# A change to a kernel

A Trainium2 kernel in Tile for eight cores. Each change is traced through the code before it is run; then its result is given, and at the end why.

## The inputs

From the reference program:

~~~python
D_MODEL = 1024
BATCH = 1
SEQ = 256
DEPTH = 2
CHUNK = 64
MEM_LEN = 256
D_MIX = D_MODEL
D_POOL = D_MIX // 4
D_SCONV = (D_MIX - D_POOL) // 2
D_CONF = D_MIX - D_POOL - D_SCONV
POOL_WINDOWS = (2, 4, 8, 16)
N_POOL_GROUPS = len(POOL_WINDOWS)
POOL_GROUP = D_POOL // N_POOL_GROUPS
SCONV_WIDTH = 3
CONF_WIDTH = 31
SPLITS = (D_POOL, D_POOL + D_SCONV, D_POOL + 2 * D_SCONV, D_POOL + 3 * D_SCONV,
          D_POOL + 3 * D_SCONV + D_CONF)
D_IN = D_POOL + 3 * D_SCONV + 2 * D_CONF
N_MEM_HEADS = 4
MEM_HEAD_DIM = D_MODEL // N_MEM_HEADS
D_FF = 2816
N_EXPERTS = 8
TOP_K = 2
D_FF_EXPERT = 3584
N_DENSE = (DEPTH + 1) // 2
N_MOE = DEPTH // 2
EPS = 1e-6
kernel_name = "hybrid_pool_sconv_conformer_moe_trunk"
_drawn_inputs = setup_float32
def setup_float32(seed: int = 0) -> dict:
    key = jax.random.key(0)
    ks = jax.random.split(key, 32)
    def nrm(k, shape, scale):
        return jax.random.normal(k, shape, dtype=jnp.float32) * scale
    def gain(k, shape):
        return 1.0 + 0.1 * jax.random.normal(k, shape, dtype=jnp.float32)
    L = DEPTH
    return {
        'x': nrm(ks[0], (BATCH, SEQ, D_MODEL), 1.0),
        'mem': nrm(ks[1], (BATCH, MEM_LEN, D_MODEL), 1.0),
        'mix_norm_g': gain(ks[2], (L, D_MODEL)),
        'w_in': nrm(ks[3], (L, D_MODEL, D_IN), D_MODEL ** -0.5),
        'pool_w': nrm(ks[4], (L, N_POOL_GROUPS, POOL_GROUP, POOL_GROUP), POOL_GROUP ** -0.5),
        'pool_scale': gain(ks[5], (L, D_POOL)),
        'sconv_w': nrm(ks[6], (L, SCONV_WIDTH, D_SCONV), SCONV_WIDTH ** -0.5),
        'conf_w': nrm(ks[7], (L, CONF_WIDTH, D_CONF), CONF_WIDTH ** -0.5),
        'conf_b': nrm(ks[8], (L, D_CONF), 0.02),
        'conf_ln_g': gain(ks[9], (L, D_CONF)),
        'conf_ln_b': nrm(ks[10], (L, D_CONF), 0.02),
        'group_norm_g': gain(ks[11], (L, D_MIX)),
        'w_out': nrm(ks[12], (L, D_MIX, D_MODEL), D_MIX ** -0.5),
        'mem_norm_g': gain(ks[13], (D_MODEL,)),
        'w_mem_kv': nrm(ks[14], (D_MODEL, 2 * D_MODEL), D_MODEL ** -0.5),
        'xattn_norm_g': gain(ks[15], (L, D_MODEL)),
        'w_q': nrm(ks[16], (L, D_MODEL, D_MODEL), D_MODEL ** -0.5),
        'w_o': nrm(ks[17], (L, D_MODEL, D_MODEL), D_MODEL ** -0.5),
        'ffn_norm_g': gain(ks[18], (L, D_MODEL)),
        'w_gu_dense': nrm(ks[19], (N_DENSE, D_MODEL, 2 * D_FF), D_MODEL ** -0.5),
        'w_down_dense': nrm(ks[20], (N_DENSE, D_FF, D_MODEL), D_FF ** -0.5),
        'w_router': nrm(ks[21], (N_MOE, D_MODEL, N_EXPERTS), D_MODEL ** -0.5),
        'w_gu_moe': nrm(ks[22], (N_MOE, N_EXPERTS, D_MODEL, 2 * D_FF_EXPERT), D_MODEL ** -0.5),
        'w_down_moe': nrm(ks[23], (N_MOE, N_EXPERTS, D_FF_EXPERT, D_MODEL), D_FF_EXPERT ** -0.5),
        'final_norm_g': gain(ks[24], (D_MODEL,)),
    }
def setup_float32(seed=0):
    import zlib
    import numpy as np
    out = dict(_drawn_inputs(seed))
    spreads = {}
    factors = {'xattn_norm_g': 2.779}
    for name, (base, spread) in spreads.items():
        noise = np.random.default_rng([zlib.crc32(name.encode()), seed]).standard_normal(out[name].shape)
        drawn = base * np.exp(spread * noise) if base else spread * noise
        out[name] = __import__('jax').numpy.asarray(drawn.astype(out[name].dtype))
    for name, factor in factors.items():
        out[name] = (out[name] * factor).astype(out[name].dtype)
    return out
def setup_inputs():
    return {k: jnp.asarray(v).astype(jnp.bfloat16) for k, v in setup_float32(0).items()}
~~~

## The kernel

This version passes the check below. Parts that the changes do not touch are left out, as marked.

~~~python
import contextlib
import numpy as np
import concourse.bass as bass
import concourse.tile as tile
from concourse import mybir
BF = mybir.dt.bfloat16
F32 = mybir.dt.float32
ACT = mybir.ActivationFunctionType
ALU = mybir.AluOpType
AX = mybir.AxisListType
G8 = [list(range(8))]
M8 = ("core_a", "core_b", "hbm")
EPS = 1e-6
D, T = 1024, 256
FF = 2816
FE = 3584
KB = 1024
WINDOW = 6
S_FEW, S_MANY = 88, 112
S_MORE = ((112, 128), (240, 16))
def input_shard_spec():
    return {
# ... lines 23 to 35 left out
NJ = 416
NCB = NJ + 128 + 128 + 256 + 2
def _consts_bf():
    ident = np.zeros((128, NJ), np.float32)
    ident[:, 160:288] = np.eye(128)
    tri = np.triu(np.ones((128, 128), np.float32), 1)
    ones = np.ones((128, 128), np.float32)
    iota = np.tile(np.arange(256, dtype=np.float32)[None, :], (128, 1))
    ind1 = np.zeros((128, 2), np.float32)
    ind1[64:96, 0] = 1.0
    ind1[0:48, 1] = 1.0
    return np.concatenate([ident, tri, ones, iota, ind1], axis=1)
def _pool_mats():
    m = np.zeros((4, 128, 2, 256), np.float32)
    for g, w in enumerate((2, 4, 8, 16)):
        a = np.zeros((256, 256), np.float32)
        for t in range(256):
            lo = max(0, t - w + 1)
            a[lo:t + 1, t] = 1.0 / min(t + 1, w)
            a[t, t] -= 1.0
        m[g] = a.reshape(2, 128, 256).transpose(1, 0, 2)
    return m
def kernel(tc, ins, outs):
# ... lines 59 to 63 left out
    ET = mybir.EngineType
    with tc.sbuf_pool(name="pp", bufs=1) as pp, tc.sbuf_pool(name="big", bufs=1) as big, \
            tc.psum_pool(name="ps", bufs=5) as psp, \
            tc.manual_schedule(engines={ET.PE, ET.Activation, ET.DVE}), contextlib.ExitStack() as stack:
        V, A, PE, P_ = nc.vector, nc.scalar, nc.tensor, nc.gpsimd
        tt, stt, ts = V.tensor_tensor, V.scalar_tensor_tensor, V.tensor_scalar
        act, mm = A.activation, PE.matmul
        def ps(shape, dt=F32, name="ps"):
            return psp.tile(shape, dt, name=name, tag="ps", bufs=5)
        def pl_(shape, dt=F32, name="pl"):
            return psp.tile(shape, dt, name=name, tag="lg", bufs=2)
        class Region:
            def __init__(self, base, size):
                self.base, self.size, self.cur = base, size, 0
            def reset(self, cur=0):
                self.cur = cur
            def __call__(self, shape, dt, name):
                n = int(np.prod(shape[1:])) * (4 if dt == F32 else 2)
                n = (n + 31) // 32 * 32
                assert self.cur + n <= self.size, (name, self.cur, n, self.size)
                t = big.tile(shape, dt, name=name, offset=self.base + self.cur)
                self.cur += n
                return t
        RA = Region(0, 80 * KB)
        RD = Region(112 * KB, 40 * KB)
        W = Region(152 * KB, 16 * KB)
        A.preload_act_table_set("natural_log_exp_and_others")
        CB = pp.tile([128, NCB - NJ], BF, name="CB")
        IDT = pp.tile([128, NJ], BF, name="IDT")
        CF = pp.tile([128, 2], F32, name="CF")
        V.memset(CF[:, 0:1], EPS)
        V.memset(CF[:, 1:2], -float(np.log(16.0)))
        ident, tri, ones = IDT[:, 160:288], CB[:, 0:128], CB[:, 128:256]
        iota, ind1 = CB[:, 256:512], CB[0:96, 512:514]
# ... lines 98 to 100 left out
        wmp = psp.tile([128, 512], F32, name="wmp", tag="wm", bufs=1)
        def warm(n, w=None):
            w = CB[:, 0:512] if w is None else w
            for _ in range(n):
                mm(wmp[:], w[:, 0:128], w, start=True, stop=True)
        bulk = []
        win = [WINDOW]
        def wrow(dst, src):
            i = nc.sync.dma_start(dst, src)
            if len(bulk) >= WINDOW + 8:
                tc.add_manual_dep(i.ins, bulk[-win[0]].ins.name,
                                  mybir.DependencyInfo(mybir.DependencyClass.Sync, mybir.DependencyReason.DATA),
                                  reason="bounds the bytes queued ahead of an exchange")
            bulk.append(i)
# ... lines 115 to 118 left out
        VR = RA([64, 128], BF, "VR")
        VA = RA([8, 128], BF, "VA")
        CW = RA([62, 384], BF, "CW")
        CFB = [R([1, 384], BF, f"CFB{l}") for l, R in ((0, RA), (1, RD))]
# ... lines 123 to 127 left out
        xalls = [pp.tile([128, 8, 288], BF, name=f"xall{i}") for i in range(2)]
        for t in xalls:
            V.memset(t[:, :, 0:32], 0.0)
        rx0 = pp.tile([128, 8, 256], BF, name="rx0")
        rx1 = pp.tile([128, 8, 256], BF, name="rx1")
        S8s = [pp.tile([128, 8, 2], F32, name=f"S8{i}") for i in range(2)]
        S16 = pp.tile([128, 8, 4], F32, name="S16")
        yc_all = pp.tile([128, 8, 96], BF, name="yc_all")
# ... lines 136 to 143 left out
        def vrow(key, ap, n, c0=0, w=128, eng=None, at=None):
            r = nrow[0] if at is None else at
            (eng or P_).dma_start(VR[r:r + n, c0:c0 + w], ap)
            if at is None:
                rows[key] = r
                nrow[0] += n
# ... lines 150 to 163 left out
        def load_wc(l, R):
            w = ins["w_in"][l, :, :].rearrange("(k p) c -> p k c", p=128)
            Wc[l] = []
            for k2 in range(4):
                t = R([128, 2, 768], BF, f"wc{l}{k2}")
                if l == 0:
                    wrow(t[:], w[:, 2 * k2:2 * k2 + 2, 1408:2176])
                else:
                    for i in range(2):
                        wrow(t[:, i, :], w[:, 2 * k2 + i, 1408:2176])
                Wc[l].append(t)
        def load_wab(l, R):
            w = ins["w_in"][l, :, :].rearrange("(k p) c -> p k c", p=128)
            Wab[l] = R([128, 8, 144], BF, f"wab{l}")
            for i, base in enumerate((256, 640, 1024)):
                wrow(Wab[l][:, :, 48 * i:48 * i + 48], w[:, :, bass.ds(sp_pid * 48 + base, 48)])
            Wp[l] = R([128, 8, 64], BF, f"wp{l}")
            wrow(Wp[l][:], w[:, :, bass.ds((sp_pid // 2) * 64, 64)])
            PW[l] = R([64, 32], BF, f"pw{l}")
            wrow(PW[l][:], ins["pool_w"][l, 0, :, :])
        def load_out(l, R):
            wo = ins["w_out"][l, :, :]
            Woc[l] = R([128, 3, 128], BF, f"woc{l}")
            wrow(Woc[l][:], wo[640:1024, :].rearrange("(k p) c -> p k c", p=128))
            Woab[l] = R([96, 8, 128], BF, f"woab{l}")
            wrow(Woab[l][0:48, :, :], wo[256:640, :].rearrange("(r p) c -> p r c", p=48))
            wrow(Woab[l][64:96, :, :], wo[0:256, :].rearrange("(r p) c -> p r c", p=32))
        def load_attn(l, R):
            Wq[l] = R([128, 8, 256], BF, f"wq{l}")
            for k in range(0, 8, 2):
                wrow(Wq[l][:, k:k + 2, :], ins["w_q"][l, k * 128:(k + 2) * 128, :].rearrange("(k p) c -> p k c", p=128))
            Wo[l] = R([128, 8, 128], BF, f"wo{l}")
            for k in range(0, 8, 4):
                wrow(Wo[l][:, k:k + 4, :], ins["w_o"][l, k * 128:(k + 4) * 128, :].rearrange("(k p) c -> p k c", p=128))
# ... lines 198 to 200 left out
        dv_half = V.snap(dv_pid % 2)
# ... lines 202 to 211 left out
        PM = RD([128, 2, 256], BF, "PM")
# ... lines 213 to 239 left out
        wrt = pp.tile([128, 8, 9], BF, name="wrt")
# ... lines 241 to 245 left out
        GW, DW = {}, {}
        SLOT = {0: 5, 1: 6, 2: 0, 3: 1, 4: 2, 5: 3, 6: 4}
        def load_gu(j):
            t = big.tile([128, 2, 8, 512], BF, name=f"gw{j}", offset=SLOT[j] * 16 * KB)
            for b in range(2):
                for k in range(8):
                    wrow(t[:, b, k, :], wgu[:, k, b * FE + j * 512:b * FE + (j + 1) * 512])
            GW[j] = t
        def load_dn(j):
            t = big.tile([128, 4, D], BF, name=f"dw{j}", offset=(112 + 8 * j) * KB)
            for i in range(4):
                for h in range(2):
                    wrow(t[:, i, h * 512:(h + 1) * 512], wdn[:, 4 * j + i, h * 512:(h + 1) * 512])
            DW[j] = t
        win[0] = WINDOW
        load_gu(0)
        load_gu(1)
        def rsqrt(dst, src, n):
            act(dst, src, ACT.Ln, bias=epsc[0:src.shape[0], :], scale=1.0 / n)
            act(dst, dst, ACT.Exp, scale=-0.5)
        def sigmoid_of(dst, src):
            act(dst, src, ACT.Exp, scale=-1.0)
            act(dst, dst, ACT.Ln, bias=1.0)
            act(dst, dst, ACT.Exp, scale=-1.0)
        def send(dst, src, pat, a2a=False):
            sem = sems.pop(0)
            inc = cc.remote_dma_broadcast_einops(dst, src, remote_sem=sem, **{"rearrange" if a2a else "repeat": pat})
            return sem, inc, dst
        def recv(*tokens):
            for sem, inc, dst in tokens:
                cc.wait_inc(sem, inc, acquire=[dst])
        def rms_stats(src, o):
            ss = pp.tile([128, 2], F32, name="ss", bufs=2)
            act(o[:, 0, :], src[:, 0, :], ACT.Square, accum_out=ss[:, 0:1])
            stt(o[:, 1, :], src[:, 1, :], 1.0, src[:, 1, :], ALU.mult, ALU.mult, accum_out=ss[:, 1:2])
            rr = pp.tile([128, 2], F32, name="rr", bufs=2)
            rsqrt(rr[:], ss[:], D)
            return rr
        def transpose_gain(src, dst_fn, gfn, k2, both=True):
            p = ps([128, 2, 256], BF)
            for kk in range(2):
                for n in range(2):
                    k = 2 * k2 + kk
                    PE.transpose(p[:, kk, n * 128:(n + 1) * 128], src[:, n, k * 128:(k + 1) * 128], ident)
            ts(dst_fn(2 * k2), p[:, 0, :], gfn(2 * k2), None, ALU.mult)
            if both:
                act(dst_fn(2 * k2 + 1), p[:, 1, :], ACT.Copy, scale=gfn(2 * k2 + 1))
            else:
                ts(dst_fn(2 * k2 + 1), p[:, 1, :], gfn(2 * k2 + 1), None, ALU.mult)
        VT = pp.tile([128, 64], F32, name="VT")
        def vec(key, i=0, n=1):
            return VT[:, rows[key] + i:rows[key] + i + n]
        warm(6, wz[:])
        rr0 = rms_stats(xt, xn)
        g0 = pp.tile([128, 8], F32, name="g0")
# ... lines 301 to 316 left out
        xres = pp.tile([128, T], F32, name="xres")
        xgp = pp.tile([128, T], F32, name="xgp")
        def late_small():
            p = ps([128, 64], BF)
            PE.transpose(p[:], VR[:], IDT[0:64, 160:224])
            V.tensor_copy(VT[:], p[:])
            p = ps([128, 256], BF)
            for n in range(2):
                PE.transpose(p[:, n * 128:(n + 1) * 128], xres0[:, n, :], ident)
            A.copy(xres[:], p[:])
        KT = RD([128, 2, 256], BF, "KT")
        Vm = RD([128, 2, 256], BF, "Vm")
        def mem_pieces():
            mn = big.tile([128, D], BF, name="mn", offset=0)
            mT = big.tile([128, 8, 256], BF, name="mT", offset=4 * KB)
            ms = pp.tile([128, 2], F32, name="ms")
            rm = pp.tile([128, 2], F32, name="rm")
            kp, vp = [None], [None]
            def stats(n):
                act(mn[:], memt[:, n, :], ACT.Square, accum_out=ms[:, n:n + 1])
            def tr(k2):
                transpose_gain(memt, lambda k: mT[:, k, :], lambda k: vec("memg", k), k2, False)
            def k_mm(j):
                if j == 0:
                    kp[0] = ps([128, 2, 256])
                for k in range(8):
                    mm(kp[0][:, j, :], wkv[:, k, j * 128:(j + 1) * 128], mT[:, k, :], start=(k == 0), stop=(k == 7))
            def k_out():
                rsqrt(rm[:], ms[:], D)
                p = ps([128, 256])
                row_of(p, hilo(rm[:], 2), 128)
                r = pp.tile([128, 256], F32, name="rmr", tag="me")
                A.copy(r[:], p[:])
                for j in range(2):
                    tt(KT[:, j, :], kp[0][:, j, :], r[:], ALU.mult)
            def v_mm(j):
                p = ps([128, 256])
                for k in range(8):
                    mm(p[:], mT[:, k, j * 128:(j + 1) * 128], wkv[:, k, 256:512], start=(k == 0), stop=(k == 7))
                act(Vm[:, j, :], p[:], ACT.Copy, scale=rm[:, j:j + 1])
            return stats, tr, k_mm, k_out, v_mm
        nx = [0]
        def prep_x(gv):
            ts(xgp[:], xres[:], gv, None, ALU.mult)
        def send_x(dp, gv, wn=7):
            xall, S8 = xalls[nx[0] % 2], S8s[nx[0] % 2]
            nx[0] += 1
            xg = pp.tile([128, T], BF, name="xg", tag="xg")
# ... lines 365 to 367 left out
            sq = pp.tile([128, 2, 256], BF, name="sq", tag="dgs")[:, 0, :]
# ... lines 369 to 373 left out
            s1 = pp.tile([128, 2], F32, name="s1")
# ... lines 375 to 378 left out
        def s_sum(S8):
            ss = pp.tile([128, 2], F32, name="ssum2", bufs=2)
            V.tensor_reduce(ss[:], S8[:].rearrange("p r n -> p n r"), AX.X, ALU.add)
            return ss
        def hilo(c, n):
            h = pp.tile([128, 2, 4], BF, name="hl", bufs=2)
            V.tensor_copy(h[:, 0, 0:n], c)
            tt(h[:, 1, 0:n], c, h[:, 0, 0:n], ALU.subtract)
            return h[:, :, 0:n]
        def row_of(p, h, M):
            n = h.shape[2]
            for v in range(2):
                for i in range(n):
                    mm(p[:, i * 128:(i + 1) * 128], h[:, v, i:i + 1].broadcast_to([128, M]), ident,
                       start=(v == 0 and i == 0), stop=(v == 1), skip_group_check=True)
        def r_tok(S8):
            rt = pp.tile([128, 2], F32, name="rt", bufs=2)
            rsqrt(rt[:], s_sum(S8)[:], D)
            return rt
        def mixer(l, h, S8, gnext, mem=None):
# ... lines 399 to 402 left out
            def zmm(z, base, k, ct, **kw):
                mm(z[:, ct, 0:62], wc[k // 2][:, k % 2, base + ct * 128:base + (ct + 1) * 128], h[:, k, bass.ds(pe_win, 62)], **kw)
# ... lines 405 to 415 left out
            def zsm(i, k0=0, k1=8):
                if k0 == 0:
                    zs[i] = ps([48, 256], name=f"zs{i}")
                for k in range(k0, k1):
                    mm(zs[i][:], wab[:, k, 48 * i:48 * i + 48], h[:, k, 32:288], start=(k == 0), stop=(k == 7))
# ... lines 421 to 424 left out
            gm = pp.tile([48, 2, 256], F32, name="gm", tag="me")
# ... lines 426 to 468 left out
            def taps(k0, k1):
                win = bass.AP(tensor=hc[:].tensor, offset=hc[:].offset + k0, ap=[hc[:].ap[0], [1, k1 - k0], [62, 3], [1, 32]])
                tt(prod[:, k0:k1, :, :], win, cwx[l][:, k0:k1, :, :], ALU.mult)
            def up_mm():
                for n in range(2):
                    for k in range(8):
                        mm(up[:, n, :], h[:, k, 32 + 128 * n:160 + 128 * n], wp[:, k, :], start=(k == 0), stop=(k == 7))
            def conv(k0, k1):
                if k0 == 0:
                    for ct in range(3):
                        mm(cp[:, ct, :], CFB[l][0:1, ct * 128:(ct + 1) * 128], ones[0:1, 0:32], start=(ct == 0), stop=False, skip_group_check=True)
                for k in range(k0, k1):
                    mm(cp[:], ident, prod[:, k, :, :], start=False, stop=(k == 30), skip_group_check=True)
            KS = ((0, 11), (11, 21), (21, 31))
# ... lines 483 to 510 left out
            def pool_mm():
                for n in range(2):
                    mm(pl[:], ut[:, n, :], PM[:, n, :], start=(n == 0), stop=(n == 1))
# ... lines 514 to 534 left out
            def colsum(i):
                for j in range(3):
                    for ct in range(3):
                        mm(vp[:, i, j, :], ones, cq[:, ct, :], start=(ct == 0), stop=(ct == 2))
# ... lines 539 to 543 left out
            def scale_yab():
                ts(yab[:], yraw[:], vec("gnab", l)[0:96, :], None, ALU.mult)
                return send(rx0[0:96, :, :], yab[:], "R p f -> S p R f")
            def norm_c():
                tt(cs[:], cs[:], rs_[:], ALU.mult)
                tt(cs[:], cs[:], b3(vec("lnb", 3 * l, 3)), ALU.add)
                ts(s2g[:], cs[:], -44.0, None, ALU.max)
            def group_stats():
                p = ps([128, 2, 2])
                for n in range(2):
                    mm(p[:, n, :], ysq[:, n * 128:(n + 1) * 128], ind1, start=True, stop=True)
                s2 = W([128, 2, 2], F32, "s2")
                for i, m in enumerate((256, 384)):
                    ts(s2[:, i, :], p[:, :, i], 1.0 / m, None, ALU.mult)
                return send(S16[:], s2[:].rearrange("p a b -> p (a b)"), "R p f -> S p R f")
            def scale_out():
                for ct in range(3):
                    ts(Woc[l][:, ct, :], Woc[l][:, ct, :], vec("gnc", 3 * l + ct), None, ALU.mult)
                prep_x(gnext)
# ... lines 563 to 596 left out
            colsum(1)
            rsqrt(rs_[:], vp[:, 1, :, :], 384)
            ycb = W([128, 3, 32], BF, "ycb")
            tt(ycb[:], cs[:], rs_[:], ALU.mult)
            recv(tab)
            if l:
                recv(tS)
            tyc = send(yc_all[:], ycb[:].rearrange("p a b -> p (a b)"), "R p f -> S p R f")
            if mem:
                mem[2](0)
            pa = ps([128, 2, 256])
            for i, (lo, hi) in enumerate(((64, 96), (0, 48))):
                for r in range(8):
                    mm(pa[:, i, :], Woab[l][lo:hi, r, :], rx0[lo:hi, r, :], start=(r == 0 and i == 0), stop=(r == 7), skip_group_check=True)
            if not l:
                recv(tS)
            sab = W([128, 4], F32, "sab")
            V.tensor_reduce(sab[:], S16[:].rearrange("p r n -> p n r"), AX.X, ALU.add)
            rsqrt(sab[:], sab[:], 1)
            p2 = ps([128, 512])
            row_of(p2, hilo(sab[:], 4), 128)
            rab = pp.tile([128, 2, 256], F32, name="rab", tag="me")
            rbb = pp.tile([128, 2, 256], BF, name="rbb", tag="dgs")
            for i in range(2):
                A.copy(rab[:, i, :], p2[:, i * 256:(i + 1) * 256])
                tt(rbb[:, i, :], pa[:, i, :], rab[:, i, :], ALU.mult)
            if mem:
                mem[0](0)
            recv(tyc)
            ycv = yc_all[:].rearrange("p r (c t) -> p r c t", c=3)
            dp = pl_([128, 256], name="dp")
            for i in range(2):
                mm(dp[:], ident, rbb[:, i, :], start=(i == 0), stop=False, skip_group_check=True)
            for ct in range(3):
                mm(dp[:].rearrange("p (r t) -> p r t", r=8), Woc[l][:, ct, :], ycv[:, :, ct, :], start=False, stop=(ct == 2), skip_group_check=True)
            return dp
        def attention(l, xall, S8, gnext, mid=None):
            qp = [ps([128, 128]) for _ in range(2)]
            qT = W([128, 2, 128], BF, "qT")
            for j in range(2):
                for k in range(8):
                    mm(qp[j][:], Wq[l][:, k, j * 128:(j + 1) * 128], xall[:, k, bass.ds(pe_half + 32, 128)], start=(k == 0), stop=(k == 7))
            V.tensor_copy(qT[:, 0, :], qp[0][:])
            A.copy(qT[:, 1, :], qp[1][:])
            ss = s_sum(S8)
            rsc = W([128, 1], F32, "rsc")
            V.tensor_copy(rsc[:], ss[:, bass.ds(dv_half, 1)])
            act(rsc[:], rsc[:], ACT.Ln, bias=epsc, scale=1.0 / D)
            act(rsc[:], rsc[:], ACT.Exp, scale=-0.5, bias=CF[:, 1:2])
            sp_ = ps([128, 256])
            for j in range(2):
                mm(sp_[:], qT[:, j, :], KT[:, j, :], start=(j == 0), stop=(j == 1))
            mx = W([128, 1], F32, "mx")
            V.tensor_reduce(mx[:], sp_[:], AX.X, ALU.max)
            nb = W([128, 1], F32, "nb")
            stt(nb[:], mx[:], -1.0, rsc[:], ALU.mult, ALU.mult)
            E = W([128, 256], BF, "E")
            ssum = W([128, 1], F32, "ssum")
            act(E[:], sp_[:], ACT.Exp, bias=nb[:], scale=rsc[:], accum_out=ssum[:])
            if mid:
                mid()
            else:
                warm(2)
            ri = W([128, 1], F32, "ri")
            V.reciprocal(ri[:], ssum[:])
            dgr = W([128, 128], BF, "dgr")
            ts(dgr[:], ident, ri[:], None, ALU.mult)
            pt = [ps([128, 128]) for _ in range(2)]
            pT = W([128, 2, 128], BF, "pT")
            for j in range(2):
                mm(pt[j][:], E[:, j * 128:(j + 1) * 128], dgr[:], start=True, stop=True)
            V.tensor_copy(pT[:, 0, :], pt[0][:])
            A.copy(pT[:, 1, :], pt[1][:])
            op = [ps([128, 128]) for _ in range(2)]
            for j in range(2):
# ... lines 672 to 674 left out
            V.tensor_copy(oT[:, 0, :], op[0][:])
            A.copy(oT[:, 1, :], op[1][:])
            to = send(rx1[:], oT[:].rearrange("p a b -> p (a b)"), "R p f -> S p R f")
            prep_x(gnext)
            warm(11)
            recv(to)
            ov = rx1[:].rearrange("p (h n) (j t) -> p h n j t", n=2, j=2)
            dp = pl_([128, 256], name="dp")
            for hd in range(4):
                for j in range(2):
                    mm(dp[:].rearrange("p (n t) -> p n t", n=2), Wo[l][:, 2 * hd + j, :], ov[:, hd, :, j, :],
                       start=(hd == 0 and j == 0), stop=(hd == 3 and j == 1))
            return dp
        def reduce_scatter(trs, gnext, n=11):
            prep_x(gnext)
            warm(n)
            recv(trs)
            dp = pl_([128, 256], name="dp")
            for r in range(8):
                mm(dp[:], ident, rx0[:, r, :], start=(r == 0), stop=(r == 7))
            return dp
        def ffn_dense(xall, S8, gnext):
# ... lines 697 to 702 left out
            PJ = (128, 128, 96)
            def zmm(b, j, z, k0=0, k1=8):
                for k in range(k0, k1):
                    mm(z[0:PJ[j], :], wgd[:, k, b * 352 + j * 128:b * 352 + j * 128 + PJ[j]], xall[:, k, 32:288], start=(k == 0), stop=(k == 7))
                return z
            zg = [zmm(0, 0, ps([128, 256])), ps([128, 256])]
            zmm(0, 1, zg[1], 0, 4)
            p = pl_([128, 256], name="rbp")
            rt = r_tok(S8)
            A.copy(g[:, 0, :], zg[0][:])
            row_of(p, hilo(rt[:], 2), 128)
            rb = pp.tile([128, 256], F32, name="rbf", tag="me")
            A.copy(rb[:], p[:])
            zmm(0, 1, zg[1], 4, 8)
            zg.append(zmm(0, 2, ps([128, 256])))
            zu = [zmm(1, j, ps([128, 256]) if j < 2 else pl_([128, 256], name="zu2")) for j in range(3)]
            def gate(j):
                M = PJ[j]
                if j == 0:
                    tt(g[:, 0, :], g[:, 0, :], p[:], ALU.mult)
                else:
                    tt(g[0:M, j, :], zg[j][0:M, :], rb[0:M, :], ALU.mult)
                ts(gb[0:M, j, :], g[0:M, j, :], -44.0, None, ALU.max)
                act(e[0:M, j, :], gb[0:M, j, :], ACT.Exp, scale=-1.0)
                act(e[0:M, j, :], e[0:M, j, :], ACT.Ln, bias=1.0)
                act(eb[0:M, j, :], e[0:M, j, :], ACT.Exp, scale=-1.0)
            def mult(j):
                M = PJ[j]
                tt(gb[0:M, j, :], gb[0:M, j, :], rbb[0:M, :], ALU.mult)
                tt(gb[0:M, j, :], gb[0:M, j, :], eb[0:M, j, :], ALU.mult)
                tt(actT[0:M, j, :], zu[j][0:M, :], gb[0:M, j, :], ALU.mult)
# ... lines 734 to 741 left out
            def down(m, js):
                if m not in pd:
                    pd[m] = ps([128, 256])
                for j in js:
                    mm(pd[m][:], wdd[0:PJ[j], j, m * 128:(m + 1) * 128], actT[0:PJ[j], j, :], start=(j == 0), stop=(j == 2))
            for m in range(4):
                down(m, (0, 1))
            for m in range(8):
                down(m, (2,) if m < 4 else (0, 1, 2))
                p = pd[m]
                if m % 2:
                    A.copy(pt8[:, m, :], p[:])
                else:
                    V.tensor_copy(pt8[:, m, :], p[:])
            return reduce_scatter(send(rx0[:], pt8[:], "R p S f -> S p R f", a2a=True), gnext)
        def moe(xall, S8):
            lp = ps([128, 2, 16])
            for n in range(2):
                for k in range(8):
                    mm(lp[:, n, 0:9], xall[:, k, 32 + n * 128:160 + n * 128], wrt[:, k, :], start=(k == 0), stop=(k == 7))
            tps = []
            for n in range(2):
                p = [ps([128, 512], BF) for _ in range(2)]
                for k in (4, 5, 6, 7, 0, 1, 2, 3):
                    PE.transpose(p[k // 4][:, (k % 4) * 128:(k % 4 + 1) * 128], xall[:, k, 32 + n * 128:160 + n * 128], ident)
                tps.append(p)
            rt = pp.tile([128, 2], F32, name="rt", bufs=2)
            rsqrt(rt[:], s_sum(S8)[:], D)
            lg = pp.tile([128, 2, 9], F32, name="lg")
            m8 = pp.tile([128, 2, 8], F32, name="m8")
            msk = W([128, 2], BF, "msk")
            mskf = pp.tile([128, 2], F32, name="mskf")
            for n in range(2):
                ts(lg[:, n, :], lp[:, n, 0:9], rt[:, n:n + 1], None, ALU.mult)
                V.max(m8[:, n, :], lg[:, n, 0:8])
            tt(msk[:], lg[:, :, 8], m8[:, :, 1], ALU.is_ge)
            warm(5)
            xtok = W([128, 2, D], BF, "xtok")
            for n in range(2):
                act(xtok[:, n, 512:], tps[n][1][:], ACT.Copy, scale=rt[:, n:n + 1])
            pp_ = ps([128, 4])
            mm(pp_[:, 0:1], tri, msk[:, 0:1], start=True, stop=True)
            mm(pp_[:, 1:2], tri, msk[:, 1:2], start=True, stop=False)
            mm(pp_[:, 1:2], ones, msk[:, 0:1], start=False, stop=True)
            cp_ = pl_([1, 8])
            msk8 = pp.tile([128, 2, 8], BF, name="msk8")
            for n in range(2):
                ts(msk8[:, n, :], lg[:, n, 0:8], m8[:, n, 1:2], None, ALU.is_ge)
            for n in range(2):
                mm(cp_[:], ones[:, 0:1], msk8[:, n, :], start=(n == 0), stop=(n == 1))
            warm(3)
            tt(mskf[:], lg[:, :, 8], m8[:, :, 1], ALU.is_ge)
            ts(xtok[:, 0, 0:512], tps[0][0][:], rt[:, 0:1], None, ALU.mult)
            pos = pp.tile([128, 2], F32, name="pos")
            V.tensor_copy(pos[:], pp_[:, 0:2])
            cnt = pp.tile([1, 1], mybir.dt.int32, name="cnt")
            S = S_MANY
            P = pp.tile([128, 2, 128], BF, name="P", tag="P")
            Pg = pp.tile([128, 2, 128], BF, name="Pg")
            for n in range(2):
                ts(P[:, n, 0:S], iota[:, 0:S], pos[:, n:n + 1], mskf[:, n:n + 1], ALU.is_equal, ALU.mult)
            ts(xtok[:, 1, 0:512], tps[1][0][:], rt[:, 1:2], None, ALU.mult)
            cmx = pp.tile([1, 1], F32, name="cmx")
            V.tensor_reduce(cmx[:], cp_[:], AX.X, ALU.max)
            V.tensor_copy(cnt[:], cmx[:])
            load_dn(5)
            load_dn(6)
            hg = pp.tile([128, 8, 128], BF, name="hg")
            for k4 in range(2):
                p = ps([128, 4, S])
                for kk in range(4):
                    k = 4 * k4 + kk
                    for n in range(2):
                        mm(p[:, kk, :], xtok[:, n, k * 128:(k + 1) * 128], P[:, n, 0:S], start=(n == 0), stop=(n == 1))
                if k4:
                    A.copy(hg[:, 4 * k4:4 * k4 + 4, 0:S], p[:])
                else:
                    V.tensor_copy(hg[:, 4 * k4:4 * k4 + 4, 0:S], p[:])
            warm(2)
            ee = pp.tile([128, 2, 2], F32, name="ee")
            tt(ee[:, :, 0], m8[:, :, 1], m8[:, :, 0], ALU.subtract)
            tt(ee[:, :, 1], lg[:, :, 8], m8[:, :, 0], ALU.subtract)
            act(ee[:], ee[:], ACT.Exp)
            gate = pp.tile([128, 2], F32, name="gate")
            ts(gate[:], ee[:, :, 0], 1.0, None, ALU.add)
            V.reciprocal(gate[:], gate[:])
            tt(gate[:], gate[:], mskf[:], ALU.mult)
            tt(gate[:], gate[:], ee[:, :, 1], ALU.mult)
            for n in range(2):
                ts(Pg[:, n, 0:S], iota[:, 0:S], pos[:, n:n + 1], gate[:, n:n + 1], ALU.is_equal, ALU.mult)
            PgT = pp.tile([128, 2, 128], BF, name="PgT")
            acts = [pp.tile([128, 4, S_MANY], BF, name=f"act{j}") for j in range(7)]
            yT = hg
            y = pp.tile([128, D], BF, name="y")
            pt8 = rx1
            def gate_up(hgt, S, mid=None):
                for j in range(7):
                    gp = ps([128, 4, S])
                    up = ps([128, 4, S])
                    for b, z in ((0, gp), (1, up)):
                        for i4 in range(4):
                            for k in range(8):
                                mm(z[:, i4, :], GW[j][:, b, k, i4 * 128:(i4 + 1) * 128], hgt[:, k, 0:S], start=(k == 0), stop=(k == 7))
                    g = pp.tile([128, 4, S_MANY], BF, name="mg", tag="mg")
                    ts(g[:, :, 0:S], gp[:], -44.0, None, ALU.max)
                    e = pp.tile([128, 4, 128], F32, name="me", tag="me")
                    sigmoid_of(e[:, :, 0:S], g[:, :, 0:S])
                    tt(g[:, :, 0:S], up[:], g[:, :, 0:S], ALU.mult)
                    tt(acts[j][:, :, 0:S], g[:, :, 0:S], e[:, :, 0:S], ALU.mult)
                    if j == 1 and mid:
                        mid()
            def gate_T(S):
                pgt = ps([128, 2, 128], BF)
                for n in range(2):
                    PE.transpose(pgt[0:S, n, :], Pg[:, n, 0:S], ident)
                A.copy(PgT[0:S, :, :], pgt[0:S, :, :])
            def combine(y, S, add):
                for m in range(8):
                    p = ps([128, 256])
                    mm(p[:], y[0:S, m * 128:(m + 1) * 128], PgT[0:S, :, :].rearrange("s n t -> s (n t)"), start=True, stop=True)
                    if add:
                        tt(pt8[:, m, :], pt8[:, m, :], p[:], ALU.add)
                    elif m % 2:
                        A.copy(pt8[:, m, :], p[:])
                    else:
                        V.tensor_copy(pt8[:, m, :], p[:])
            def body(S):
                gate_up(hg, S, lambda: gate_T(S))
                yp = [pl_([128, 4, S], name=f"yp{h}") for h in range(2)]
                for f in range(28):
                    for m in range(8):
                        mm(yp[m // 4][:, m % 4, :], DW[f // 4][:, f % 4, m * 128:(m + 1) * 128], acts[f // 4][:, f % 4, 0:S], start=(f == 0 and m % 4 == 0), stop=(f == 27), skip_group_check=True)
                V.tensor_copy(yT[:, 0:4, 0:S], yp[0][:])
                A.copy(yT[:, 4:8, 0:S], yp[1][:])
                first = send(S16[:], m8[:, 0, 0:4], "R p f -> S p R f")
                yq = [ps([128, 512], BF) for _ in range(2)]
                for m in range(8):
                    PE.transpose(yq[m // 4][0:S, (m % 4) * 128:(m % 4 + 1) * 128], yT[:, m, 0:S], ident)
                V.tensor_copy(y[0:S, 0:512], yq[0][0:S, :])
                A.copy(y[0:S, 512:], yq[1][0:S, :])
                combine(y, S, False)
                return first
            def more():
                buf = yc_all[:].rearrange("p a b -> p (a b)")
                xk = buf[:, 0:256].rearrange("p (n d) -> p n d", n=2)
                aT = buf[:, 256:768].rearrange("p (i s) -> p i s", i=4)
                for s0, w in S_MORE:
                    for n in range(2):
                        ts(P[:, n, 0:w], iota[:, s0:s0 + w], pos[:, n:n + 1], mskf[:, n:n + 1], ALU.is_equal, ALU.mult)
                        ts(Pg[:, n, 0:w], iota[:, s0:s0 + w], pos[:, n:n + 1], gate[:, n:n + 1], ALU.is_equal, ALU.mult)
                    gate_T(w)
                    for k in range(8):
                        p = ps([128, 2, 128], BF)
                        for n in range(2):
                            PE.transpose(p[:, n, :], xall[:, k, 32 + n * 128:160 + n * 128], ident)
                        for n in range(2):
                            ts(xk[:, n, :], p[:, n, :], rt[:, n:n + 1], None, ALU.mult)
                        p = ps([128, 128])
                        for n in range(2):
                            mm(p[:, 0:w], xk[:, n, :], P[:, n, 0:w], start=(n == 0), stop=(n == 1))
                        V.tensor_copy(yT[:, k, 0:w], p[:, 0:w])
                    yp = [pl_([128, 512], name=f"yp{h}") for h in range(2)]
                    for j in range(7):
                        z = [ps([128, 512]) for _ in range(2)]
                        for b in range(2):
                            for k in range(8):
                                mm(z[b][0:w, :], yT[:, k, 0:w], GW[j][:, b, k, :], start=(k == 0), stop=(k == 7))
                        g = y[0:w, 0:512]
                        ts(g, z[0][0:w, :], -44.0, None, ALU.max)
                        e = pp.tile([128, 512], F32, name="me", tag="me")
                        sigmoid_of(e[0:w, :], g)
                        tt(g, z[1][0:w, :], g, ALU.mult)
                        tt(g, g, e[0:w, :], ALU.mult)
                        p = ps([128, 4, 128], BF)
                        for i in range(4):
                            PE.transpose(p[:, i, 0:w], y[0:w, i * 128:(i + 1) * 128], IDT[0:w, 160:160 + w])
                        V.tensor_copy(aT[:, :, 0:w], p[:, :, 0:w])
                        for i in range(4):
                            for h in range(2):
                                mm(yp[h][0:w, :], aT[:, i, 0:w], DW[j][:, i, h * 512:(h + 1) * 512],
                                   start=(j == 0 and i == 0), stop=(j == 6 and i == 3))
                    for h in range(2):
                        V.tensor_copy(y[0:w, h * 512:(h + 1) * 512], yp[h][0:w, :])
                    combine(y, w, True)
            n_tok = nc.values_load(cnt[0:1, 0:1], min_val=0, max_val=256)
            with tc.If(n_tok <= S_FEW, preferred_fallthrough_block=True) as few:
# ... lines 928 to 934 left out
        def finish(pt8, first):
# ... lines 936 to 945 left out
            rt = pp.tile([128, 2], F32, name="rt", bufs=2)
# ... lines 947 to 954 left out
        xall, S8 = send_x(dp[:], vec("xag", 0), 0)
# ... lines 956 to 965 left out
        xall, S8 = send_x(dp[:], vec("ffg", 0))
# ... lines 967 to 970 left out
        xall, S8 = send_x(dp[:], vec("mixg1"))
        W.reset()
        dp = mixer(1, xall, S8, vec("xag", 1))
        xall, S8 = send_x(dp[:], vec("xag", 1))
# ... lines 975 to 978 left out
        xall, S8 = send_x(dp[:], vec("ffg", 1))
# ... lines 980 to 982 left out
~~~

## The check

Each version is built for the chip and then run in the instruction-level simulator with its race detector on. The run must end, and the outputs must be finite and agree with the reference within bounds. A version can fail by a data race, a semaphore race, a deadlock, NaN or inf, wrong values, a read of memory that it has not written, or a refusal by the build. The simulator fills memory that was never written with NaN and refuses most reads of bytes that still belong to an earlier tile. Tile gives a tile its slot at its first write; tiles of one tag take their slots in the order in which the code first writes them, while other ready work may be reordered; a deadlock over slots is found when the kernel is built.

## Change 1, to the kernel above

~~~diff
--- before.py
+++ after.py
@@ -638,9 +638,8 @@
                     mm(qp[j][:], Wq[l][:, k, j * 128:(j + 1) * 128], xall[:, k, bass.ds(pe_half + 32, 128)], start=(k == 0), stop=(k == 7))
             V.tensor_copy(qT[:, 0, :], qp[0][:])
             A.copy(qT[:, 1, :], qp[1][:])
-            ss = s_sum(S8)
             rsc = W([128, 1], F32, "rsc")
-            V.tensor_copy(rsc[:], ss[:, bass.ds(dv_half, 1)])
+            V.tensor_reduce(rsc[:], S8[:, :, bass.ds(dv_half, 1)].rearrange("p r n -> p n r"), AX.X, ALU.add)
             act(rsc[:], rsc[:], ACT.Ln, bias=epsc, scale=1.0 / D)
             act(rsc[:], rsc[:], ACT.Exp, scale=-0.5, bias=CF[:, 1:2])
             sp_ = ps([128, 256])
@@ -648,15 +647,17 @@
                 mm(sp_[:], qT[:, j, :], KT[:, j, :], start=(j == 0), stop=(j == 1))
             mx = W([128, 1], F32, "mx")
             V.tensor_reduce(mx[:], sp_[:], AX.X, ALU.max)
+            nrsc = W([128, 1], F32, "nrsc")
+            ts(nrsc[:], rsc[:], -1.0, None, ALU.mult)
             nb = W([128, 1], F32, "nb")
-            stt(nb[:], mx[:], -1.0, rsc[:], ALU.mult, ALU.mult)
+            tt(nb[:], mx[:], nrsc[:], ALU.mult)
             E = W([128, 256], BF, "E")
             ssum = W([128, 1], F32, "ssum")
             act(E[:], sp_[:], ACT.Exp, bias=nb[:], scale=rsc[:], accum_out=ssum[:])
             if mid:
                 mid()
             else:
-                warm(2)
+                warm(7)
             ri = W([128, 1], F32, "ri")
             V.reciprocal(ri[:], ssum[:])
             dgr = W([128, 128], BF, "dgr")
@@ -676,7 +677,7 @@
             A.copy(oT[:, 1, :], op[1][:])
             to = send(rx1[:], oT[:].rearrange("p a b -> p (a b)"), "R p f -> S p R f")
             prep_x(gnext)
-            warm(11)
+            warm(10)
             recv(to)
             ov = rx1[:].rearrange("p (h n) (j t) -> p h n j t", n=2, j=2)
             dp = pl_([128, 256], name="dp")
@@ -759,69 +760,81 @@
             for n in range(2):
                 for k in range(8):
                     mm(lp[:, n, 0:9], xall[:, k, 32 + n * 128:160 + n * 128], wrt[:, k, :], start=(k == 0), stop=(k == 7))
-            tps = []
-            for n in range(2):
-                p = [ps([128, 512], BF) for _ in range(2)]
-                for k in (4, 5, 6, 7, 0, 1, 2, 3):
-                    PE.transpose(p[k // 4][:, (k % 4) * 128:(k % 4 + 1) * 128], xall[:, k, 32 + n * 128:160 + n * 128], ident)
-                tps.append(p)
-            rt = pp.tile([128, 2], F32, name="rt", bufs=2)
-            rsqrt(rt[:], s_sum(S8)[:], D)
             lg = pp.tile([128, 2, 9], F32, name="lg")
             m8 = pp.tile([128, 2, 8], F32, name="m8")
             msk = W([128, 2], BF, "msk")
             mskf = pp.tile([128, 2], F32, name="mskf")
+            V.tensor_copy(lg[:], lp[:, :, 0:9])
             for n in range(2):
-                ts(lg[:, n, :], lp[:, n, 0:9], rt[:, n:n + 1], None, ALU.mult)
                 V.max(m8[:, n, :], lg[:, n, 0:8])
             tt(msk[:], lg[:, :, 8], m8[:, :, 1], ALU.is_ge)
-            warm(5)
+            tt(mskf[:], lg[:, :, 8], m8[:, :, 1], ALU.is_ge)
             xtok = W([128, 2, D], BF, "xtok")
-            for n in range(2):
-                act(xtok[:, n, 512:], tps[n][1][:], ACT.Copy, scale=rt[:, n:n + 1])
-            pp_ = ps([128, 4])
+            rs = W([128, 128], F32, "rs_tok")
+            S = S_MANY
+            P = pp.tile([128, 2, 128], BF, name="P", tag="P")
+            Pg = pp.tile([128, 2, 128], BF, name="Pg")
+            pos = pp.tile([128, 2], F32, name="pos")
+            msk8 = pp.tile([128, 2, 8], BF, name="msk8")
+            rt = pp.tile([128, 2], F32, name="rt", bufs=2)
+            tps = [[None, None], [None, None]]
+            def tok(n, h):
+                p = tps[n][h] = ps([128, 512], BF)
+                for k in range(4):
+                    PE.transpose(p[:, k * 128:(k + 1) * 128], xall[:, 4 * h + k, 32 + n * 128:160 + n * 128], ident)
+            tok(0, 1)
+            tok(0, 0)
+            pp_ = pl_([128, 4])
             mm(pp_[:, 0:1], tri, msk[:, 0:1], start=True, stop=True)
             mm(pp_[:, 1:2], tri, msk[:, 1:2], start=True, stop=False)
             mm(pp_[:, 1:2], ones, msk[:, 0:1], start=False, stop=True)
+            tok(1, 1)
+            tok(1, 0)
+            A.copy(xtok[:, 0, 512:], tps[0][1][:])
+            V.tensor_copy(pos[:], pp_[:, 0:2])
+            for n in range(2):
+                ts(P[:, n, 0:S], iota[:, 0:S], pos[:, n:n + 1], mskf[:, n:n + 1], ALU.is_equal, ALU.mult)
+            ss = s_sum(S8)
+            A.copy(xtok[:, 1, 512:], tps[1][1][:])
+            V.tensor_copy(xtok[:, 0, 0:512], tps[0][0][:])
+            rsqrt(rt[:], ss[:], D)
+            V.tensor_copy(xtok[:, 1, 0:512], tps[1][0][:])
+            warm(2)
+            hg = pp.tile([128, 8, 128], BF, name="hg")
+            hp = {}
+            def gather(h):
+                p = hp[h] = ps([128, 4, S])
+                for kk in range(4):
+                    k = 4 * h + kk
+                    for n in range(2):
+                        mm(p[:, kk, :], xtok[:, n, k * 128:(k + 1) * 128], P[:, n, 0:S], start=(n == 0), stop=(n == 1))
+            gather(1)
+            hl = hilo(rt[:], 2)
+            rp = pl_([128, S])
+            for v in range(2):
+                for n in range(2):
+                    mm(rp[:], hl[:, v, n:n + 1].broadcast_to([128, 128]), P[:, n, 0:S], start=(v == 0 and n == 0), stop=(v == 1 and n == 1))
+            gather(0)
+            A.copy(rs[:, 0:S], rp[:])
+            for h in (1, 0):
+                tt(hg[:, 4 * h:4 * h + 4, 0:S], hp[h][:], rs[:, 0:S].unsqueeze(1).broadcast_to([128, 4, S]), ALU.mult)
+            load_dn(5)
+            load_dn(6)
+            cnt = pp.tile([1, 1], mybir.dt.int32, name="cnt")
             cp_ = pl_([1, 8])
-            msk8 = pp.tile([128, 2, 8], BF, name="msk8")
             for n in range(2):
                 ts(msk8[:, n, :], lg[:, n, 0:8], m8[:, n, 1:2], None, ALU.is_ge)
             for n in range(2):
                 mm(cp_[:], ones[:, 0:1], msk8[:, n, :], start=(n == 0), stop=(n == 1))
-            warm(3)
-            tt(mskf[:], lg[:, :, 8], m8[:, :, 1], ALU.is_ge)
-            ts(xtok[:, 0, 0:512], tps[0][0][:], rt[:, 0:1], None, ALU.mult)
-            pos = pp.tile([128, 2], F32, name="pos")
-            V.tensor_copy(pos[:], pp_[:, 0:2])
-            cnt = pp.tile([1, 1], mybir.dt.int32, name="cnt")
-            S = S_MANY
-            P = pp.tile([128, 2, 128], BF, name="P", tag="P")
-            Pg = pp.tile([128, 2, 128], BF, name="Pg")
-            for n in range(2):
-                ts(P[:, n, 0:S], iota[:, 0:S], pos[:, n:n + 1], mskf[:, n:n + 1], ALU.is_equal, ALU.mult)
-            ts(xtok[:, 1, 0:512], tps[1][0][:], rt[:, 1:2], None, ALU.mult)
             cmx = pp.tile([1, 1], F32, name="cmx")
             V.tensor_reduce(cmx[:], cp_[:], AX.X, ALU.max)
             V.tensor_copy(cnt[:], cmx[:])
-            load_dn(5)
-            load_dn(6)
-            hg = pp.tile([128, 8, 128], BF, name="hg")
-            for k4 in range(2):
-                p = ps([128, 4, S])
-                for kk in range(4):
-                    k = 4 * k4 + kk
-                    for n in range(2):
-                        mm(p[:, kk, :], xtok[:, n, k * 128:(k + 1) * 128], P[:, n, 0:S], start=(n == 0), stop=(n == 1))
-                if k4:
-                    A.copy(hg[:, 4 * k4:4 * k4 + 4, 0:S], p[:])
-                else:
-                    V.tensor_copy(hg[:, 4 * k4:4 * k4 + 4, 0:S], p[:])
             warm(2)
             ee = pp.tile([128, 2, 2], F32, name="ee")
             tt(ee[:, :, 0], m8[:, :, 1], m8[:, :, 0], ALU.subtract)
             tt(ee[:, :, 1], lg[:, :, 8], m8[:, :, 0], ALU.subtract)
-            act(ee[:], ee[:], ACT.Exp)
+            for n in range(2):
+                act(ee[:, n, :], ee[:, n, :], ACT.Exp, scale=rt[:, n:n + 1])
             gate = pp.tile([128, 2], F32, name="gate")
             ts(gate[:], ee[:, :, 0], 1.0, None, ALU.add)
             V.reciprocal(gate[:], gate[:])
@@ -840,8 +853,8 @@
                     up = ps([128, 4, S])
                     for b, z in ((0, gp), (1, up)):
                         for i4 in range(4):
-                            for k in range(8):
-                                mm(z[:, i4, :], GW[j][:, b, k, i4 * 128:(i4 + 1) * 128], hgt[:, k, 0:S], start=(k == 0), stop=(k == 7))
+                            for k in (4, 5, 6, 7, 0, 1, 2, 3):
+                                mm(z[:, i4, :], GW[j][:, b, k, i4 * 128:(i4 + 1) * 128], hgt[:, k, 0:S], start=(k == 4), stop=(k == 3))
                     g = pp.tile([128, 4, S_MANY], BF, name="mg", tag="mg")
                     ts(g[:, :, 0:S], gp[:], -44.0, None, ALU.max)
                     e = pp.tile([128, 4, 128], F32, name="me", tag="me")
@@ -855,8 +868,8 @@
                 for n in range(2):
                     PE.transpose(pgt[0:S, n, :], Pg[:, n, 0:S], ident)
                 A.copy(PgT[0:S, :, :], pgt[0:S, :, :])
-            def combine(y, S, add):
-                for m in range(8):
+            def combine(y, S, add, ms=range(8)):
+                for m in ms:
                     p = ps([128, 256])
                     mm(p[:], y[0:S, m * 128:(m + 1) * 128], PgT[0:S, :, :].rearrange("s n t -> s (n t)"), start=True, stop=True)
                     if add:
@@ -866,20 +879,29 @@
                     else:
                         V.tensor_copy(pt8[:, m, :], p[:])
             def body(S):
+                def to_tok(h):
+                    yq = ps([128, 512], BF)
+                    for m in range(4):
+                        PE.transpose(yq[0:S, m * 128:(m + 1) * 128], yT[:, 4 * h + m, 0:S], ident)
+                    V.tensor_copy(y[0:S, h * 512:(h + 1) * 512], yq[0:S, :])
                 gate_up(hg, S, lambda: gate_T(S))
-                yp = [pl_([128, 4, S], name=f"yp{h}") for h in range(2)]
-                for f in range(28):
-                    for m in range(8):
-                        mm(yp[m // 4][:, m % 4, :], DW[f // 4][:, f % 4, m * 128:(m + 1) * 128], acts[f // 4][:, f % 4, 0:S], start=(f == 0 and m % 4 == 0), stop=(f == 27), skip_group_check=True)
-                V.tensor_copy(yT[:, 0:4, 0:S], yp[0][:])
-                A.copy(yT[:, 4:8, 0:S], yp[1][:])
-                first = send(S16[:], m8[:, 0, 0:4], "R p f -> S p R f")
-                yq = [ps([128, 512], BF) for _ in range(2)]
-                for m in range(8):
-                    PE.transpose(yq[m // 4][0:S, (m % 4) * 128:(m % 4 + 1) * 128], yT[:, m, 0:S], ident)
-                V.tensor_copy(y[0:S, 0:512], yq[0][0:S, :])
-                A.copy(y[0:S, 512:], yq[1][0:S, :])
-                combine(y, S, False)
+                first = None
+                for h in range(2):
+                    yp = pl_([128, 4, S], name=f"yp{h}")
+                    for f in range(28):
+                        for m in range(4):
+                            mm(yp[:, m, :], DW[f // 4][:, f % 4, (4 * h + m) * 128:(4 * h + m + 1) * 128], acts[f // 4][:, f % 4, 0:S], start=(f == 0 and m == 0), stop=(f == 27), skip_group_check=True)
+                        if h and f == 6:
+                            to_tok(0)
+                        if h and f == 14:
+                            combine(y, S, False, range(4))
+                    if h:
+                        A.copy(yT[:, 4:8, 0:S], yp[:])
+                    else:
+                        V.tensor_copy(yT[:, 0:4, 0:S], yp[:])
+                        first = send(S16[:], m8[:, 0, 0:4], "R p f -> S p R f")
+                to_tok(1)
+                combine(y, S, False, range(4, 8))
                 return first
             def more():
                 buf = yc_all[:].rearrange("p a b -> p (a b)")
~~~

### Trace

1. The hunks, in order.
 - `attention`: `ss` goes. `rsc` is a `tensor_reduce` of `S8[:, :, bass.ds(dv_half, 1)]`. A new `W` tile `nrsc` takes 32 bytes. `nb` comes from `tt`. Warm counts change (2 to 7, 11 to 10), touching `wmp` only.
 - `moe` routing: `lg` holds raw logits. `rt` is computed later. `tps` tiles are made by `tok(n, h)`. `pp_` moves from tag "ps" to "lg". `xtok` is an unscaled copy. New `W` tile `rs_tok` (512 bytes), new "lg" tile `rp`, new use of tag "hl". `hg` is the gathered product times `rs`. `load_dn(5)`, `load_dn(6)` and the count come after it. `ee` is scaled by `rt` in the Exp.
 - `gate_up`: k order 4..7, 0..3, with start at 4 and stop at 3.
 - `combine`: a list `ms`.
 - `body`: one "lg" tile per half, with `to_tok(0)` and half of `combine` inside the second half; `send` of `first` moves up.

2. Attention scale. `S8` is [128, 8, 2]; the slice is [128, 8, 1], rearranged to [128, 1, 8], reduced over X to [128, 1]. That equals the former column `dv_half` of the sum over r. The register belongs to the Vector engine (`dv_half = V.snap(...)`), which issues the reduce. Removing `ss` removes one allocation of "ssum2" and no wait that another instruction relied on; `rsc` has the same S8 dependence.

3. `nb`. `ts(nrsc[:], rsc[:], -1.0, ...)` reads `rsc` after ACT's Exp, and Tile inserts that wait. Then `tt(nb[:], mx[:], nrsc[:])` gives -mx·rsc, the old value. Both inputs are SBUF tiles starting at partition 0. `nrsc` is written just before its only read.

4. Is routing on raw logits the same? `rt` is a positive per-token factor, so the order of eight logits is unchanged. `V.tensor_copy(lg[:], lp[:, :, 0:9])` writes all nine columns before `V.max`. The comparisons `lg[:, :, 8] >= m8[:, :, 1]` use unscaled copies consistently. The softmax difference is restored by `act(ee[:, n, :], ee[:, n, :], ACT.Exp, scale=rt[:, n:n + 1])`. The gate is thus 1/(1+e0)·e1·mask as before.

5. PSUM tag "ps", five slots. `lp` takes slot 0, `tok(0,1)` 1, `tok(0,0)` 2, `tok(1,1)` 3, `tok(1,0)` 4. `gather(1)` takes slot 0, freed by the `lg` copy early on DVE. `gather(0)` takes slot 1, freed by `A.copy(xtok[:, 0, 512:], ...)`. In `gate_up` j=0, `gp` takes 2 and `up` takes 3, freed by the DVE copy of (0,0) and the ACT copy of (1,1). At j=1, `gp` takes 4 and `up` takes 0, freed by the first `tt(hg...)`; `pgt` takes 1, freed by the second. Every freeing instruction stands earlier in program order.

6. Tag "lg", two slots: `pp_` A, `rp` B, `cp_` A, `yp0` B, `yp1` A. `cp_` waits for `V.tensor_copy(pos[:], pp_[:, 0:2])`; `yp0` for `A.copy(rs...)`; `yp1` for the `cmx` reduce. All precede the new writer. The preceding `dp` tiles were consumed in `send_x`, part of which is left out, but moe takes its `xall` from there.

7. Can the three in-order engines form a cycle? DVE: lg, max, masks, pos, P, s_sum, xtok copies, hilo, tt. ACT: two xtok copies, rsqrt (needs s_sum), rs copy. PE: tok, tok, pp_, tok, tok, warm, gather(1), rp (needs hilo), gather(0). hilo waits for rsqrt, which waits for s_sum, which stands earlier on DVE. gather(0) waits only for DVE copies ahead of hilo. No cycle.

8. `rp` values. lhsT is `hl[:, v, n]` broadcast to 128 columns and rhs is `P[:, n, 0:S]`, so every output row holds the sum over tokens of rt·P, i.e. the rt of the token in each slot. Start is at v=0, n=0 and stop at v=1, n=1: one group of four matmuls on 112 columns. The high and low bf16 parts give nearly fp32. Empty slots give 0, and hg there is 0·0. `tt(hg...)` has one PSUM input (`hp[h]`) and one SBUF input, which is legal; the Trainium skill limits VectorE to one PSUM tensor. Copying bf16 transposes into `xtok` without scaling loses nothing, since `xall` is bf16, so rounding happens once.

9. `pp_` groups: the second start in column 1 clears bits of the bank, not data, as the Trainium skill says of `first_mm`; column 0 was already complete. Only columns 0:2 are read.

10. Does `load_dn` overwrite live bytes? DW5 starts at 152 KiB and DW6 at 160 KiB, exactly the `W` region with `xtok`, `msk` and the new `rs`. Last reads: `msk` in `pp_`, `xtok` in `gather(0)`, `rs` in the second `tt(hg...)`. All are written above `load_dn(5)`, and no printed `W` tile of `moe` is touched later. The old tiles' accessors order the DMAs.

11. `W` space grows by 32 bytes per attention and 512 bytes in `moe`; the total is not formed here.

12. `gate_up`: k=4 starts and k=3 stops; the eight products are the same set.

13. `body`. For h=0, f=0, m=0 starts; m=1..3 find clear bits and overwrite; f=1..27 add. The tile is 4·112·4 = 1792 bytes, one bank. h=1 has its own bank. At h=1, f=6, `to_tok(0)` reads `yT[:, 0:4]`, written at the end of h=0 by DVE. `yT` is `hg`; its last gate-up reads precede on PE. The transposes go to a "ps" bank, so the open group in `yp1` keeps its bits. At f=14 `combine` reads `y[0:S, 0:512]` from `to_tok(0)` and `PgT` from the j=1 `gate_T`. After the loop the halves 4..7 follow. m=0..7 of `pt8` are each written once before `more` adds.

14. `first`: `send(S16[:], m8[:, 0, 0:4], ...)` is issued in h=0 only, one per `body` call, as before. Could a peer still be reading its S16? The last printed read is `sab` in mixer 1, before that peer's `dp`, whose exchanges this core received before reaching `moe`. The receive is in `finish`, partly left out.

15. `more` still scales by `rt[:, n:n + 1]`, and `rt` has two slots; it reads `P`, `gate`, `mskf`, all still written. No name is lost: `cnt`, `hg`, `pos`, `msk8`, `S` are all defined before use.

16. Weighing: the riskiest new access is `rs` in the `W` bytes that DW5/DW6 overwrite, closed by `tt(hg...)` standing ahead of `load_dn(5)`. The remaining doubt is the `W` total. No fault was found; the forecast is that the version passes.

Verdict before the run: it passes the check (chance of passing: 86 in 100).

### Result

The version passed the check.

## Why change 1 passed

A near version deadlocked:

~~~text
concourse.bass_interp.DeadlockException: Deadlock detected!
Tile rs_tok_1736 (needed by I-1737, InstTensorCopy from kernel.py::820) is waiting for a slot of tag 'offset=159776 bytes=512 bufs=1 align_bytes=32' of pool 'big' (bufs=1); live tiles on the bytes of that tag's free slots: dw5_1691.
If tiles on the same bytes must be live at the same time, give one of them other bytes, for example with offset= or a larger ring window.
Core 0, ins I-1738, InstTensorTensor from kernel.py::822 deadlocked waiting for instruction I-1737, InstTensorCopy from kernel.py::820 to complete in instruction I-1738
[cut]
~~~

From that version to this one:

~~~diff
--- before.py
+++ after.py
@@ -771,4 +771,5 @@
             tt(mskf[:], lg[:, :, 8], m8[:, :, 1], ALU.is_ge)
             xtok = W([128, 2, D], BF, "xtok")
+            rs = W([128, 128], F32, "rs_tok")
             S = S_MANY
             P = pp.tile([128, 2, 128], BF, name="P", tag="P")
@@ -800,6 +801,4 @@
             V.tensor_copy(xtok[:, 1, 0:512], tps[1][0][:])
             warm(2)
-            load_dn(5)
-            load_dn(6)
             hg = pp.tile([128, 8, 128], BF, name="hg")
             hp = {}
@@ -817,8 +816,9 @@
                     mm(rp[:], hl[:, v, n:n + 1].broadcast_to([128, 128]), P[:, n, 0:S], start=(v == 0 and n == 0), stop=(v == 1 and n == 1))
             gather(0)
-            rs = W([128, 128], F32, "rs_tok")
             A.copy(rs[:, 0:S], rp[:])
             for h in (1, 0):
                 tt(hg[:, 4 * h:4 * h + 4, 0:S], hp[h][:], rs[:, 0:S].unsqueeze(1).broadcast_to([128, 4, S]), ALU.mult)
+            load_dn(5)
+            load_dn(6)
             cnt = pp.tile([1, 1], mybir.dt.int32, name="cnt")
             cp_ = pl_([1, 8])
~~~

The weak place is the storage of `rs`. With `W` at 152 KiB (155648), `msk` takes 32 bytes and `xtok` 4096, so `rs` starts at 159776, the offset in the message, and ends at 160288. `load_dn(5)` puts its tile at (112 + 8 * 5) = 152 KiB, bytes 155648 to 163840, so `rs` lies inside it.

A rule stated under the check decides: Tile gives a tile its slot at its first write, not at the `tile()` call. In the near version `load_dn(5)` stood above `A.copy(rs[:, 0:S], rp[:])`. Tile dw5_1691 took the bytes first, and the copy I-1737 waited for its release. That release needs the `DW[f // 4]` matmuls of `body`, which need `acts`, hence `hg`, hence I-1738, the `tt(hg...)` that waits for I-1737. The cycle closes while building, so nothing reaches a chip.

Here the first write of `rs` and both reads in `tt(hg...)` stand above `load_dn(5)`. The load therefore waits for `rs`, and no ring forms. Moving the `W(...)` call up changes nothing: both places follow `xtok`, so the offset is the same. `xtok` and `msk` were already written above the load in the near version, so only `rs` could fail there.

The trace in hindsight. The forecast was right. Step 10 decided it: "All are written above `load_dn(5)`", though it did not say that the slot goes to the first writer.

Step 7 is false in "gather(0) waits only for DVE copies ahead of hilo". By step 5's own count its PSUM slot 1 is freed by ACT's `A.copy(xtok[:, 0, 512:], ...)`, which also precedes it, so no cycle follows.

Step 16 is true but loose in "the `W` bytes that DW5/DW6 overwrite": the two loads together cover `W`, but `rs` ends at 160288 and DW6 starts at 163840, so only DW5 covers it.

The message's offset settles step 11 for the printed `W` tiles of `moe`: 4640 of 16384 bytes. Step 14 leaned on left-out lines, and the simulator pass settles its S16 doubt only for the simulator.

To carry over. When a load into fixed-offset bytes is placed among scratch tiles on those bytes, check that each such tile's first write stands above the load if the loaded tile's readers depend on it. As long as the offset stays the same, where the `tile()` call stands does not matter for the slot.
